# A change to a kernel

A Trainium2 kernel in raw Bass. Each change is traced through the code before it is run; then its result is given, and at the end why.

## The inputs

From the reference program:

~~~python
D_MODEL = 2048
BATCH = 1
SEQ = 256
DEPTH = 2
DEC_BATCH = 8
DEC_SEQ = 4
PAST_LEN = 1024
PAGE_SIZE = 128
N_A_LAYERS = (DEPTH + 1) // 2
N_C_LAYERS = DEPTH // 2
CONV_W = 4
GDN_HEADS = 8
GDN_DK = 128
GDN_DV = 128
GDN_QK = GDN_HEADS * GDN_DK
GDN_WIDTH = GDN_HEADS * GDN_DV
GDN_QKV = 2 * GDN_QK + GDN_WIDTH
GDN_CHUNK = 64
LRU_WIDTH = D_MODEL // 2
LRU_BLOCKS = 8
LRU_BW = LRU_WIDTH // LRU_BLOCKS
LRU_C = 8.0
IN_A = GDN_QKV + GDN_WIDTH + 2 * GDN_HEADS + 2 * LRU_WIDTH
MIX_A = GDN_WIDTH + LRU_WIDTH
MLA_HEADS = 16
Q_LORA = 512
KV_LORA = 512
QK_NOPE = 128
QK_ROPE = 64
V_HEAD = 128
IN_C = Q_LORA + KV_LORA + QK_ROPE
MLA_SCALE = (QK_NOPE + QK_ROPE) ** -0.5
ROPE_BASE = 10000.0
Q_BLOCK = 128
D_FF = 4 * D_MODEL
PLE_DIM = 256
EPS = 1e-6
kernel_name = 'hybrid_gdn_rglru_mla_decoder_step'
~~~

## The kernel

This version passes the check below. Parts that the changes do not touch are left out, as marked.

~~~python
import numpy as np
from contextlib import ExitStack
import concourse.bass as bass
from concourse import mybir
F32 = mybir.dt.float32
F32R = mybir.dt.float32r
I32 = mybir.dt.int32
ALU = mybir.AluOpType
ACT = mybir.ActivationFunctionType
AX = mybir.AxisListType
ds = bass.ds
D_MODEL, SEQ, BS, TS = 2048, 256, 8, 4
NS = BS * TS
NT = SEQ + NS
DEPTH, PLE = 2, 256
HG, DK = 8, 128
QKV, LRU = 3 * HG * DK, 1024
KT = D_MODEL // 128
HM, NOPE, ROPE, VH = 16, 128, 64, 128
# ... lines 20 to 23 left out
EPS = 1e-6
MLA_SCALE = (NOPE + ROPE) ** -0.5
# ... lines 26 to 29 left out
C_MIX, C_FFN, C_FIN, C_CONV = 0, 32, 64, 80
# ... lines 31 to 34 left out
S_QKV = 0
# ... lines 36 to 43 left out
S_INC = S_GATE0 + 16
# ... lines 45 to 52 left out
def constants():
# ... lines 54 to 65 left out
    own = np.zeros((128, BS), f)
# ... lines 67 to 73 left out
    c0 = np.concatenate([lev.reshape(128, -1), up, up_s, own, sel, keep], axis=1)
# ... lines 75 to 78 left out
    half = ROPE // 2
# ... lines 80 to 88 left out
    c1 = np.concatenate([cm3, new, np.cos(ang).astype(f), np.sin(ang).astype(f), rot], axis=1)
# ... lines 90 to 113 left out
    def after(self, ins):
        ins.then_inc(self.sem, 1)
        self.n += 1
        value = self.n
        for t, per in self.turns:
            value = value + t * per
        self.eng.wait_ge(self.sem, value)
# ... lines 121 to 133 left out
        self.nc, self.at = nc, start
# ... lines 135 to 140 left out
def semaphores(nc, ctx, m):
    def sem(name):
        return ctx.enter_context(nc.semaphore(name))
    def sems(names):
        return [sem(name) for name in names.split()]
    m.l_id, m.l_par, m.l_x, m.l_hist, m.l_ab, m.l_pg = sems(
        "l_id l_par l_x l_hist l_ab l_pg")
    m.l_c0, m.l_c1, m.l_p, m.o_cs, m.o_lru = sems(
        "l_c0 l_c1 l_p o_cs o_lru")
    m.o_c, m.o_y, m.wh_done = sems(
        "o_c o_y wh_done")
    m.split_done, m.slot_used, m.act_own, m.dve_own, m.pool_own, m.ones_set = sems(
        "split_done slot_used act_own dve_own pool_own ones_set")
    m.x_tr, m.h_ready, m.fh_done, m.fl_done, m.ss_done, m.ss_mm = sems(
        "x_tr h_ready fh_done fl_done ss_done ss_mm")
    m.r_inv, m.r_ready, m.pre_ready, m.pre_saved, m.hist_in, m.conv_done = sems(
        "r_inv r_ready pre_ready pre_saved hist_in conv_done")
    m.conv_act, m.z_raw, m.z_act, m.ly_raw, m.ly_act, m.gate_mm = sems(
        "conv_act z_raw z_act ly_raw ly_act gate_mm")
    m.gate_act, m.mixh_done, m.mixl_done, m.head_end, m.g_stage, m.g_eb = sems(
        "gate_act mixh_done mixl_done head_end g_stage g_eb")
    m.g_diff, m.g_dec, m.g_row, m.g_tr, m.g_gram, m.g_bt1 = sems(
        "g_diff g_dec g_row g_tr g_gram g_bt1")
    m.g_t1, m.g_lt, m.g_q, m.g_qc, m.g_tb, m.g_inv = sems(
        "g_t1 g_lt g_q g_qc g_tb g_inv")
    m.g_v0, m.g_vn0, m.g_xs, m.g_xt, m.g_xtr, m.g_s1 = sems(
        "g_v0 g_vn0 g_xs g_xt g_xtr g_s1")
    m.g_s1c, m.g_x1, m.g_v1, m.g_vn1, m.g_rs, m.g_vs = sems(
        "g_s1c g_x1 g_v1 g_vn1 g_rs g_vs")
    m.g_vns, m.g_vm, m.g_s2, m.g_o, m.g_ds, m.s2_done = sems(
        "g_vns g_vm g_s2 g_o g_ds s2_done")
    m.s8_done, m.u_done, m.fuh_done, m.fu_done, m.p_tr, m.pt_done = sems(
        "s8_done u_done fuh_done fu_done p_tr pt_done")
    m.ph_done, m.pl_done, m.ple_mm, m.ple_ev, m.gt_raw, m.gt_act = sems(
        "ph_done pl_done ple_mm ple_ev gt_raw gt_act")
    m.c_raw, m.uq_ev, m.kv_t, m.kv_tc, m.kv_k, m.kv_q = sems(
        "c_raw uq_ev kv_t kv_tc kv_k kv_q")
    m.kv_ev, m.l_ov, m.pa_s, m.pa_m, m.pa_e, m.pa_p = sems(
        "kv_ev l_ov pa_s pa_m pa_e pa_p")
    m.pa_t, m.pa_tc, m.pa_o, m.patt_out, m.sa_q = sems(
        "pa_t pa_tc pa_o patt_out sa_q")
    m.sa_ta, m.sa_tb, m.sa_tk, m.sa_ac, m.sa_bc, m.sa_kpc = sems(
        "sa_ta sa_tb sa_tk sa_ac sa_bc sa_kpc")
# ... lines 184 to 191 stand in the diff
        m.eg_done = m.kde_done = m.on_sq = m.on_rt = m.c_sq = m.c_rt = m.cqh_done = m.ckh_done = m.ckn_done = sem("act_steps")
    m.par_done = m.lam_abs = m.hist_done = m.ba_done = m.csr_done = m.lm_done = m.lt_done = \
        m.lo_done = m.ob_done = m.lrow_done = m.l2_inv = m.l2_ref = m.l2_done = m.beta_done = m.a_abs = m.gc_done = \
        m.dl_done = m.nbg_done = m.scal_done = m.on_inv = m.on_ref = m.og_done = m.kpr_done = m.c_inv = \
        m.cn_done = m.cql_done = m.kpe_done = m.ckl_done = m.ctok_done = m.qp_done = sem("dve_steps")
    m.g_bb, m.g_kd = sems("g_bb g_kd")
    m.sv_done, m.atth_done, m.attl_done = sems("sv_done atth_done attl_done")
    m.r_done = sem("r_done")
    m.sa_r, m.sa_av, m.sa_at = sems("sa_r sa_av sa_at")
    m.cache_full = [sem(f"cache_full{i}") for i in range(4)]
    m.w_full = [sem(f"w_full{i}") for i in range(4)]
    m.s8_full, m.o_s2, m.o_s8 = ([sem(f"{n}{i}") for i in range(2)] for n in ("s8_full", "o_s2", "o_s8"))
    m.gw_full = [sem(f"gw_full{i}") for i in range(2)]
def memory(nc, ctx):
# ... lines 206 to 208 left out
    def at(name, offset, shape, dt=F32):
        return nc.alloc_sbuf_tensor_at(name, [128] + shape, dt, offset=offset)
    K = 1024
# ... lines 212 to 214 left out
    m.Wh = at("Wh", o + 32 * K, [2, 2048], F32R)
    m.Wl = at("Wl", o + 48 * K, [2, 2048], F32R)
    o += 64 * K
    T1 = NT * 4
    R = KT * T1
    m.hT = at("hT", o, [KT, NT])
    oA, oB = o + R, o + 3 * R
    oAl, oBl = oA + R, oB + R
    m.Ah, m.Al = at("Ah", oA, [KT, NT], F32R), at("Al", oAl, [KT, NT], F32R)
# ... lines 224 to 227 left out
    m.ones = at("ones", o + 1024, [128])
    m.par = at("par", o + 1536, [320])
    o += 1536 + 1280
    oR = o
    m.rB = at("rB", o, [NT])
    m.ssacc = at("ssacc", o + T1, [2, NT])
# ... lines 234 to 261 left out
    m.cst0 = at("cst0", oBl + 2 * K, [NC0])
# ... lines 263 to 265 left out
    m.sqg = at("sqg", oA, [16, NT])
    m.scal = at("scal", oB, [HG, 12])
    m.rs16, m.ms16, m.nf16 = (at(n, oB + 512 + i * T1, [NT]) for i, n in enumerate(("rs16", "ms16", "nf16")))
    m.g = []
    rest = Row(nc, oAl)
    for x, start in enumerate((oX, oA)):
# ... lines 272 to 275 left out
        g.TT, g.Qs, g.Bt = p.next(f"TT{x}", [2, 2, 128]), p.next(f"Qs{x}", [2, 128]), p.next(f"Bt{x}", [2, 128])
# ... lines 277 to 280 left out
        assert p.at <= start + 16 * T1
# ... lines 282 to 284 left out
    assert rest.at <= oAl + 16 * T1
    o = oL
    m.u = at("u", o, [2, NT])
    m.usq = at("usq", o + 2 * T1, [2, NT])
    m.gt = at("gt", o + 4 * T1, [2, NT])
    m.ptok = at("ptok", o + 6 * T1, [3, PLE])
    m.pTh = at("pTh", o + 6 * T1 + 3072, [2, NT], F32R)
# ... lines 292 to 297 stand in the diff
    m.cqh = at("cqh", o, [4, NT], F32R)
    m.cql = at("cql", o + 4 * T1, [4, NT], F32R)
    m.c = at("c", o + 8 * T1, [8, NT])
    m.qlat = at("qlat", o, [4, BS, HM, TS])
# ... lines 302 to 304 left out
    o += 16 * T1
    m.kpR = at("kpR", oA + 17 * T1, [NT])
    m.kpe = at("kpe", o, [NT])
    o += T1
    m.ckh = at("ckh", o, [4, NT], F32R)
    m.ckl = at("ckl", o + 4 * T1, [4, NT], F32R)
# ... lines 311 to 315 left out
    o += 8 * T1
    m.qn = at("qn", o, [HM, NT])
    m.qp = at("qp", o + HM * T1, [8, NT])
    o -= 2 * K
    m.ckT = at("ckT", o, [4, PAST])
    m.kpT = at("kpT", o + 16 * K, [PAST])
    m.accT = at("accT", o + 20 * K, [4, HM, NS])
    assert o + 20 * K + 8192 <= end, (o + 20 * K + 8192, end)
    m.sc8 = at("sc8", oR, [PAST + NS])
    m.csq = at("csq", oA, [8, NT])
    m.rtmp = at("rtmp", oA, [8, NT])
    m.rc, m.msc, m.nfc = (at(n, oA + i * T1, [2, NT]) for i, n in ((8, "rc"), (18, "msc"), (20, "nfc")))
    m.ctok = at("ctok", oA + 10 * T1, [3, 576])
    m.kno = at("kno", oA, [2, 2, SEQ])
# ... lines 330 to 342 left out
    m.ps = ctx.enter_context(nc.psum_tensor("ps", [128, 8, 512], F32))
# ... lines 344 to 359 left out
def sync_program(sp, m, a):
    def load(S, i, it, src, view=None):
        j = ring(S, i)
        if not (isinstance(it, int) and S + i + 4 * it < 4):
            sp.wait_ge(m.split_done, it * 4 + (S + i - 3))
        dst = m.W[:, j, :].rearrange("p (k n) -> p k n", k=8) if view is None else view(m.W[:, j, :])
        sp.dma_start(dst, src).then_inc(m.w_full[j], 16)
    def k16(S, w, col0, count, it0=0, rows=None, first=0):
        wv = w.rearrange("(k p) n -> p k n", p=128)
        def turn(t):
            for i in range(4):
                r = slice(8 * (i % 2), 8 * (i % 2) + 8) if rows is None else ds(rows + 8 * (i % 2), 8)
                load(S, i, it0 + t, wv[:, r, ds(t * 512 + (col0 + 256 * (i // 2)), 256)])
        for t in range(first):
            turn(t)
        with sp.Fori(abs(first), count) as t:
            turn(t)
    def small(dst, src, s):
        sp.dma_start(dst, src).then_inc(s, 16)
# ... lines 379 to 400 left out
    k16(S_QKV, w, 0, 6, first=1)
    k16(S_Z, w, QKV, 2)
    wv = w.rearrange("(k p) n -> p k n", p=128)
    c0 = QKV + HG * DK
# ... lines 405 to 437 left out
    def heads(t):
        for x, g in enumerate(m.g):
            if not isinstance(t, int):
                sp.wait_ge(m.o_s8[x], 16 * t)
                sp.wait_ge(m.o_s2[x], 16 * t)
            sp.dma_start(g.S8[:], st[:, :, ds(2 * t + x, 1), :].rearrange("k b h v -> k b (h v)")
                         ).then_inc(m.s8_full[x], 16)
        for x, g in enumerate(m.g):
            sp.wait_ge(m.s2_done, 2 * t + (x + 1))
            sp.dma_start(a["gdn_p"][0, 0, ds(2 * t + x, 1), :, :].rearrange("h k v -> (h k) v"), g.S2[:]
                         ).then_inc(m.o_s2[x], 16)
        for x, g in enumerate(m.g):
            sp.wait_ge(m.s8_done, 2 * t + (x + 1))
            sp.dma_start(so[:, :, ds(2 * t + x, 1), :].rearrange("k b h v -> k b (h v)"), g.S8[:]
                         ).then_inc(m.o_s8[x], 16)
# ... lines 453 to 507 left out
    small(a["ckv_p"][0, 0].rearrange("(c p) n -> p c n", p=128), m.ctok[:, 0:2, 0:512], m.o_c)
    small(a["ckv_s"][0].rearrange("b t n -> (b t) n"), m.ctok[0:NS, 2, 0:512], m.o_c)
    small(a["kpe_p"][0, 0].rearrange("(c p) n -> p c n", p=128), m.ctok[:, 0:2, 512:576], m.o_c)
    small(a["kpe_s"][0].rearrange("b t n -> (b t) n"), m.ctok[0:NS, 2, 512:576], m.o_c)
# ... lines 512 to 527 left out
    sp.wait_ge(m.spv_mm, 3)
    for k in range(4):
        sp.dma_start(m.wov[:, k, :].rearrange("p (h n) -> p h n", h=HM), wk4[:, k, :, 1, :]).then_inc(m.l_ov, 16)
    for i in range(4):
        if i not in first[:2]:
# ... lines 533 to 542 stand in the diff
    for n in pages:
        full = m.cache_full[2 * (p % 2) + n // 4]
        for x in range(2):
            at = (2 * p + x) * NPG + n
            page = sp.value_load(m.pgs[0:1, at:at + 1], min_val=0, max_val=ck.shape[0] - 1)
# ... lines 548 to 551 left out
def tensor_program(pe, m):
    mm, tr = pe_matmul(m), pe_transpose(m)
    ps = m.ps
    TOK = ((0, 128, 0), (128, 128, 1), (256, NS, 2))
    def products(out, wh, wl, xh, xl, start, stop):
        mm(out, wh, xh, start, False)
        mm(out, wh, xl, False, False)
        return mm(out, wl, xh, False, stop)
    def slot_parts(S, i, k):
# ... lines 561 to 567 stand in the diff
                i = 2 * u + half
                wh, wl = slot_parts(S, i, 8)
# ... lines 570 to 579 stand in the diff
                last.then_inc(m.slot_used, 1)
    def m_x(X, kt):
        return X[:, kt, :]
    def one_tile(S, Xh, Xl, x_ready, X0, width, cols):
        b = 2 * (S // 2 % 2)
        for half in range(2):
            j = ring(S, half) % 2
            wh, wl = (x[:, j, 0:8 * width].rearrange("p (k c) -> p k c", k=8) for x in (m.Wh, m.Wl))
            pe.wait_ge(m.split_done, S + half + 1)
            for k in range(8):
                kt = 8 * half + k
                if kt % 2 == 0 and x_ready is not None:
                    pe.wait_ge(x_ready, X0 + (kt // 2 + 1))
                last = products(ps[0:cols, b, 0:NT], wh[:, k, 0:cols], wl[:, k, 0:cols], m_x(Xh, kt), m_x(Xl, kt),
                                kt == 0, kt == 15)
            last.then_inc(m.slot_used, 1)
    def norm_sum(n):
        pe.wait_ge(m.ss_done, 8 * n + 8)
        if n:
            pe.wait_ge(m.r_inv, n)
        mm(ps[:, 7, 0:NT], m.ones[:], m.ssacc[:, 0, :], True, False)
        mm(ps[:, 7, 0:NT], m.ones[:], m.ssacc[:, 1, :], False, True).then_inc(m.ss_mm, 1)
    pe.wait_ge(m.l_id, 16)
    pe.wait_ge(m.l_par, 16 * 13)
    at = 0
    for g, rows in enumerate((80, 96, 73, 64)):
        last = tr(ps[:, 4, at:at + rows], m.prow[0:rows, g, :], rows)
# ... lines 607 to 609 left out
    for n in range(8):
        if n >= 2:
            pe.wait_ge(m.h_ready, n - 1)
        for i in range(2):
            b, d = 2 * (n % 2) + i, 2 * n + i
            for c in range(2):
                tr(ps[:, b, 128 * c:128 * c + 128], m.xtok[:, c, 128 * d:128 * d + 128], 128)
            last = tr(ps[:, b, 256:NT], m.xstok[0:NS, 128 * d:128 * d + 128], NS)
        last.then_inc(m.x_tr, 1)
    pe.wait_ge(m.l_hist, 32)
    for k in range(32):
        last = tr(ps[:, 5 + k // 16, 24 * (k % 16):24 * (k % 16) + 24], m.hrow[0:24, 128 * k:128 * k + 128], 24)
    last.then_inc(m.hist_tr, 1)
# ... lines 623 to 629 stand in the diff
        k16(S_Z, t, *A, None, 0)
    one_tile(S_BA, *A, None, 0, 64, 40)
    for S in (S_LX, S_LY):
        with pe.Fori(0, 2) as t:
            k16(S, t, *A, None, 0)
    pe.wait_ge(m.pre_saved, 16)
    for g in range(2):
        if g:
            pe.wait_ge(m.csr_done, BASE["csr_done"] + 1)
        for k in range(16):
            last = tr(ps[0:27, 4 + k // 4, 128 * (k % 4):128 * (k % 4) + 128], m.cs[:, 16 * g + k, :], 128)
# ... lines 641 to 656 left out
    tr(ps[0:72, 4, 0:128], m.lo[:], 128).then_inc(m.lo_tr, 1)
    sel = m.cst0[:, NC0 - NT - 4 * HG:NC0 - NT]
# ... lines 659 to 680 left out
        for c0, n, c in TOK:
# ... lines 682 to 684 left out
    def heads(t):
# ... lines 686 to 702 left out
        for x, b, g, q, k, v in both:
# ... lines 704 to 707 left out
            tr(ps[0:NS, b + 1, 0:NS], g.Bts[0:NS, :], NS).then_inc(m.g_t1, 1)
# ... lines 709 to 735 left out
        for x, b, g, q, k, v in both:
# ... lines 737 to 740 left out
            tr(ps[0:NS, b + 1, 384:512], g.XT[:], 128).then_inc(m.g_xtr, 1)
# ... lines 742 to 761 left out
    with pe.Fori(0, HG // 2) as t:
        heads(t)
    pe.wait_ge(m.head_end, HG + 2)
    pe.wait_ge(m.on_sq, BASE["on_sq"] + 1)
    head_sums(HG).then_inc(m.on_sum, 1)
    pe.wait_ge(m.on_ref, BASE["on_ref"] + 1)
    for h in range(HG):
        last = to_all(m.rs16[0:8, :], h)
    last.then_inc(m.on_mm, 1)
    pe.wait_ge(m.og_done, BASE["og_done"] + 1)
# ... lines 772 to 779 stand in the diff
            k16(S, t + 4, *Y, m.fu_done, U0)
        with pe.Fori(1, 4) as c:
            with pe.Fori(0, 4) as t:
                k16(S, c * 8 + t, *X, None, 0)
            with pe.Fori(0, 4) as t:
                k16(S, c * 8 + t + 4, *Y, m.fu_done, c * 8 + U0)
        pe.wait_ge(m.l_p, 32 * layer + 32)
        for d in range(2):
            for c in range(2):
                tr(ps[:, 4 + d, 128 * c:128 * c + 128], m.ptok[:, c, 128 * d:128 * d + 128], 128)
            last = tr(ps[:, 4 + d, 256:NT], m.ptok[0:NS, 2, 128 * d:128 * d + 128], NS)
        last.then_inc(m.p_tr, 1)
        pe.wait_ge(m.pl_done, layer + 1)
        pe.wait_ge(m.h_ready, 24 * layer + 24)
        for i in range(2):
            wh, wl = slot_parts(S_P, i, 2)
            pe.wait_ge(m.split_done, S_P + i + 1)
            for n in range(4):
                q = 4 * i + n
                b = 2 * ((S_P // 2 + n) % 2)
                if q >= 2:
                    pe.wait_ge(m.ple_ev, 8 * layer + q - 1)
                for o in range(2):
                    c0 = 256 * n + 128 * o
                    for k in range(2):
                        last = products(ps[:, b + o, 0:NT], wh[:, k, c0:c0 + 128], wl[:, k, c0:c0 + 128],
# ... lines 806 to 815 stand in the diff
        pe.wait_ge(m.c_sq, BASE["c_sq"] + g + 1)
        for k in range(4):
            last = mm(ps[:, 4 + g, 0:NT], m.ones[:], m.csq[:, 4 * g + k, :], k == 0, k == 3)
        last.then_inc(m.c_mm, 1)
# ... lines 820 to 825 left out
    for c0, n, c in TOK:
        for k in range(4):
            last = tr(ps[0:n, (0, 1, 2)[c], 128 * k:128 * k + 128], m.c[:, 4 + k, c0:c0 + n], 128)
        last.then_inc(m.ctok_tr, 1)
    for c0, n, c in TOK:
        last = tr(ps[0:n, 7, 64 * c:64 * c + 64], m.kpe[0:64, c0:c0 + n], 64)
# ... lines 832 to 847 left out
        last = mm(ps[:, k, 0:NT], ROT, m.qp[:, k, :], True, True)
# ... lines 849 to 928 left out
    def cache_t(p, pages):
        both = m.CK[2 * (p % 2)], m.CK[2 * (p % 2) + 1]
        for n in pages:
            if n % 4 == 0:
                pe.wait_ge(m.cache_full[2 * (p % 2) + n // 4], 256 * (p // 2) + 256)
            for x, (ck, done) in enumerate(zip(both, (m.sa_ta, m.sa_tb))):
# ... lines 935 to 940 left out
                last.then_inc(done, 1)
# ... lines 942 to 973 left out
    def probs_t(p):
        pe.wait_ge(m.sa_e, p + 1)
        for half, done in enumerate((m.sa_pt, m.sa_pt2)):
# ... lines 977 to 980 left out
            last.then_inc(done, 1)
# ... lines 982 to 1025 left out
    pe.wait_ge(m.sv_done, 1)
    for g in range(4):
        last = tr(ps[:, 5, 128 * g:128 * g + 128], m.acc[:, 128 * g:128 * g + 128], 128)
    last.then_inc(m.ov_tr, 1)
    pe.wait_ge(m.attl_done, 5)
# ... lines 1031 to 1045 stand in the diff
            x = x.rearrange("p a n -> p (a n)")
        return m.nc.tensor.matmul(out, w, x, start=start, stop=stop)
    return mm
def pe_transpose(m):
    def tr(out, x, rows):
        return m.nc.tensor.transpose(out, x, m.ident[0:x.shape[0], 0:x.shape[0]])
    return tr
def split_value(S, i, it):
    return 16 * ((S + i) // 4 + 1) + it * 16
def scalar_program(act, m):
    ps = m.ps
    A = m.nc.scalar.activation
    own = Own(act, m.act_own)
    def split(S, i, it):
        s = S + i
        j = ring(S, i)
        act.wait_ge(m.w_full[j], split_value(S, i, it))
        if not (isinstance(it, int) and s + 4 * it < 2):
            act.wait_ge(m.slot_used, it * 4 + (s - 1))
        for w, x in pieces(s + 4 * it if isinstance(it, int) else -1, m.W[:, j, :], m.Wh[:, j % 2, :]):
            last = A(x, w, ACT.Copy)
        last.then_inc(m.wh_done, 1)
    def k16(S, it, evac, more=True):
        for u in range(2):
            if more or u == 0:
                split(S, 2 * u + 2, it)
                split(S, 2 * u + 3, it)
            if evac:
                evac(u)
    def f_round(n, F, gcol, Xh):
        act.wait_ge(m.h_ready, n + (8 * F + 1))
# ... lines 1077 to 1080 left out
    def root(n):
        act.wait_ge(m.r_inv, n + 1)
        A(m.rB[:], m.rB[:], ACT.Sqrt).then_inc(m.r_ready, 1)
    act.wait_ge(m.l_id, 16)
    A(m.identr[:], m.ident[:], ACT.Copy).then_inc(m.identr_set, 1)
# ... lines 1086 to 1116 left out
    def gated(x, func, raw, done):
        def turn(t):
            def evac(u):
                act.wait_ge(raw, t * 2 + (u + 1))
                A(x[:, ds(t * 4 + 2 * u, 2), :], x[:, ds(t * 4 + 2 * u, 2), :], func).then_inc(done, 1)
# ... lines 1122 to 1142 left out
    act.wait_ge(m.o_cs, 64)
# ... lines 1144 to 1147 left out
    A(m.lt[:], m.lt[:], ACT.Sqrt).then_inc(m.lroot_done, 1)
    act.wait_ge(m.ob_done, BASE["ob_done"] + 1)
    A(m.Bh[:, 8:16, :], m.la[:], ACT.Copy).then_inc(m.mixh_done, 1)
# ... lines 1151 to 1154 left out
    A(m.rs16[0:16, :], m.rs16[0:16, :], ACT.Sqrt).then_inc(m.l2_rt, 1)
    act.wait_ge(m.ba_done, BASE["ba_done"] + 1)
    A(m.betaR[0:8, :], m.betaR[0:8, :], ACT.Exp, scale=-1.0).then_inc(m.beta_e, 1)
# ... lines 1158 to 1167 left out
    def heads(t):
# ... lines 1169 to 1173 left out
        for x, b, g in both:
            act.wait_ge(m.g_row, 2 * t + (x + 1))
            act.wait_ge(m.g_tr, 2 * t + (x + 1))
            for c, n in ((0, 128), (1, 128), (2, NS)):
                last = A(g.kd[0:n, c, :], ps[0:n, b, 128 * c:128 * c + 128], ACT.Copy,
                         scale=g.sc1[0:n, 6 + c:7 + c])
# ... lines 1180 to 1185 left out
        for x, b, g in both:
            act.wait_ge(m.g_v0, 2 * t + (x + 1))
            A(g.vn[:, 0, :], ps[:, b, 0:128], ACT.Copy).then_inc(m.g_vn0, 1)
        for x, b, g in both:
            act.wait_ge(m.g_xs, 2 * t + (x + 1))
            old = ps[:, b + 3, 64:128].rearrange("p (b a t) -> p b a t", b=BS, a=2)
            A(g.XT[:].rearrange("p (b t) -> p b t", b=BS), old[:, :, 0, :], ACT.Copy).then_inc(m.g_xt, 1)
            A(g.oS[:].rearrange("p (b t) -> p b t", b=BS), old[:, :, 1, :], ACT.Copy)
        for x, b, g in both:
            act.wait_ge(m.g_s1, 2 * t + (x + 1))
            A(g.S1[:], ps[:, b, 128:256], ACT.Copy).then_inc(m.g_s1c, 1)
        for x, b, g in both:
            act.wait_ge(m.g_v1, 2 * t + (x + 1))
            A(g.vn[:, 1, :], ps[:, b + 2, 128:256], ACT.Copy).then_inc(m.g_vn1, 1)
            act.wait_ge(m.g_vs, 2 * t + (x + 1))
            A(g.vn[0:NS, 2, :], ps[0:NS, b + 3, 384:512], ACT.Copy).then_inc(m.g_vns, 1)
    with act.Fori(0, HG // 2) as t:
        heads(t)
    act.wait_ge(m.head_end, HG + 2)
    A(m.sqg[:, 0:8, :], m.conv[:, 0:8, :], ACT.Square).then_inc(m.on_sq, 1)
    act.wait_ge(m.on_inv, BASE["on_inv"] + 1)
    A(m.rs16[0:8, :], m.rs16[0:8, :], ACT.Sqrt).then_inc(m.on_rt, 1)
    act.wait_ge(m.og_done, BASE["og_done"] + 1)
    act.wait_ge(m.o_lru, 32)
    A(m.Bh[:, 0:8, :], m.conv[:, 0:8, :], ACT.Copy).then_inc(m.mixh_done, 1)
    for x in range(2):
        act.wait_ge(m.o_s2[x], 16 * HG // 2)
        act.wait_ge(m.o_s8[x], 16 * HG // 2)
# ... lines 1214 to 1219 stand in the diff
                act.wait_ge(m.u_done, c * 8 + t * 2 + (32 * layer + u + 1))
                own.after(A(m.usq[:], m.u[:], ACT.Square))
                A(Yh[:, ds(t * 4 + 2 * u, 2), :], m.usq[:], ACT.Copy).then_inc(m.fuh_done, 1)
            return evac
# ... lines 1224 to 1229 left out
        with act.Fori(0, 4) as t:
            k16(S, t + 28, lambda u: f_round(t * 2 + u, F, None, Xh))
        act.wait_ge(m.pt_done, layer + 1)
        A(m.pTh[:], m.usq[:], ACT.Copy).then_inc(m.ph_done, 1)
        split(S_P, 2, 0)
        split(S_P, 3, 0)
        def gate(t, last):
            def evac(u):
                n = t * 2 + u
                act.wait_ge(m.gt_raw, n + (8 * layer + 1))
# ... lines 1240 to 1250 stand in the diff
        k16(S_INC, t, None)
    split(S_KPE, 2, 0)
    split(S_KPE, 3, 0)
    act.wait_ge(m.c_raw, 4)
# ... lines 1255 to 1257 left out
    A(m.rc[:], m.rc[:], ACT.Sqrt).then_inc(m.c_rt, 1)
    act.wait_ge(m.cn_done, BASE["cn_done"] + 1)
    A(m.cqh[:], m.c[:, 0:4, :], ACT.Copy).then_inc(m.cqh_done, 1)
    A(m.ckh[:], m.c[:, 4:8, :], ACT.Copy).then_inc(m.ckh_done, 1)
    for i in range(8):
        split(S_UQ, i + 2, 0)
    for i in range(HM // 2 + 2):
        if i < HM // 2:
            act.wait_ge(m.kv_t, i + 1)
            A(m.wukT[:], ps[:, 0:2, :], ACT.Copy).then_inc(m.kv_tc, 1)
        if 1 <= i < HM // 2 - 1:
            split(S_UKV, i + 1, 0)
        if i >= 2:
            act.wait_ge(m.pa_o, i - 1)
            A(m.att[:, 2 * i - 4:2 * i - 2, 0:SEQ], ps[:, 7, :].rearrange("p (h n) -> p h n", h=2), ACT.Copy
              ).then_inc(m.patt_out, 1)
        if 1 <= i <= HM // 2:
            for u in range(2):
                act.wait_ge(m.pa_m, 2 * i - 1 + u)
                for g, (c0, c1) in enumerate(((0, 128), (128, 384))):
                    w = m.mx2[:, 2 * u + g, :]
                    last = A(m.sc2[:, u, c0:c1], m.sc2[:, u, c0:c1], ACT.Exp, bias=w[:, 1:2], scale=MLA_SCALE,
                             accum_out=w[:, 2:3])
                last.then_inc(m.pa_e, 1)
            if i == HM // 2:
                act.wait_ge(m.o_c, 64)
                act.wait_ge(m.ckn_tr, BASE["ckn_tr"] + 1)
                A(m.ckn[0:NS, :], ps[0:NS, 2, :], ACT.Copy).then_inc(m.ckn_done, 1)
            for u in range(2):
                act.wait_ge(m.pa_t, 2 * i - 1 + u)
                A(m.PT2[:, u, :], ps[:, 5 + u, 0:384], ACT.Copy).then_inc(m.pa_tc, 1)
    def keys_t(p, pages):
        for n in pages:
            act.wait_ge(m.sa_ta, 8 * p + n + 1)
            A(m.ckTs[0][:, :, 128 * n:128 * n + 128], ps[:, 3 + 2 * n % 3, :].rearrange("p (k n) -> p k n", k=4),
              ACT.Copy).then_inc(m.sa_ac, 1)
    keys_t(0, range(8))
    for p in range(BS // 2):
# ... lines 1296 to 1300 left out
        A(m.sc8[:, 0:PAST], ps[:, 0:2, :].rearrange("p b n -> p (b n)"), ACT.Exp, bias=w[:, 2:3],
          scale=MLA_SCALE, accum_out=w[:, 3:4])
        A(m.sc8[:, PAST:], m.nsc[:], ACT.Exp, bias=w[:, 2:3], scale=MLA_SCALE, accum_out=w[:, 4:5]
# ... lines 1304 to 1307 left out
        A(m.PT[:, 0:4, :].rearrange("p n r -> p (n r)"), ps[:, 0, :], ACT.Copy).then_inc(m.sa_ptc, 1)
# ... lines 1309 to 1312 left out
        A(m.acc[:], ps[:, 7, :], ACT.Copy, scale=w[:, 6:7]).then_inc(m.sa_av, 1)
        if more:
            keys_t(p + 1, range(4, 8))
    for g in range(4):
        A(m.Ah[:, 4 * g:4 * g + 4, 0:SEQ], m.att[:, 4 * g:4 * g + 4, 0:SEQ], ACT.Copy).then_inc(m.atth_done, 1)
        if g == 1:
            act.wait_ge(m.ov_mm, BASE["ov_mm"] + 1)
            A(m.acc[:], ps[:, 4, :], ACT.Copy).then_inc(m.sv_done, 1)
    act.wait_ge(m.ov_tr, BASE["ov_tr"] + 1)
    A(m.Ah[:, :, SEQ:NT], ps[:, 5, :].rearrange("p (h t) -> p h t", h=HM), ACT.Copy).then_inc(m.atth_done, 1)
    split(S_WO, 0, 0)
    split(S_WO, 1, 0)
    with act.Fori(0, 4) as t:
# ... lines 1326 to 1336 stand in the diff
    own = Own(dve, m.dve_own)
    TT, TS2, STT = V.tensor_tensor, V.tensor_scalar, V.scalar_tensor_tensor
    MUL, ADD, SUB, MAX = ALU.mult, ALU.add, ALU.subtract, ALU.max
    def f(x):
# ... lines 1341 to 1343 left out
    def split(S, i, it):
        j = ring(S, i)
        dve.wait_ge(m.wh_done, it * 4 + (S + i + 1))
        parts = [pieces(S + i + 4 * it if isinstance(it, int) else -1, m.W[:, j, :], x[:, j % 2, :])
# ... lines 1348 to 1351 left out
    def k16(S, it, evac, more=True, between=None):
        for u in range(2):
            if more or u == 0:
                split(S, 2 * u + 2, it)
                split(S, 2 * u + 3, it)
            if between is not None:
                between(u)
            dve.wait_ge(m.slot_used, it * 4 + (S + 2 * u + 2))
            b = 2 * ((S // 2 + u) % 2)
            evac(u, ps[:, b:b + 2, 0:NT])
    def f_low(n, F, gcol, Xh, Xl):
        dve.wait_ge(m.fh_done, n + (8 * F + 1))
        if gcol is None:
            last = TT(Xl[:, ds(n * 2, 2), :], m.hT[:, ds(n * 2, 2), :], f(Xh[:, ds(n * 2, 2), :]), SUB)
# ... lines 1366 to 1369 left out
        last.then_inc(m.fl_done, 1)
    def add_to_h(n, x):
        TT(m.hT[:, ds(n * 2, 2), :], m.hT[:, ds(n * 2, 2), :], x, ADD).then_inc(m.h_ready, 1)
    def norm(n):
        dve.wait_ge(m.ss_mm, n + 1)
        ms = m.ssacc[:, 0, :]
        own.after(TS2(ms, ps[:, 7, 0:NT], 1.0 / D_MODEL, EPS, MUL, ADD))
        V.reciprocal(m.rB[:], ms).then_inc(m.r_inv, 1)
        dve.wait_ge(m.r_ready, n + 1)
        newton(m.rB[:], ms, m.ssacc[:, 1, :])
        TT(m.rB[:], m.rB[:], m.ssacc[:, 1, :], MUL).then_inc(m.r_done, 1)
        dve.wait_ge(m.r_done, n + 1)
    def newton(r, x, factor):
        own.after(TT(factor, r, r, MUL))
        own.after(TT(factor, factor, x, MUL))
        own.after(TS2(factor, factor, -0.5, 1.5, MUL, ADD))
    dve.sem_inc(m.head_end, 2)
    dve.wait_ge(m.par_tr, BASE["par_tr"] + 1)
    V.tensor_copy(m.par[:, 0:NPAR], ps[:, 4, 0:NPAR]).then_inc(m.par_done, 1)
# ... lines 1389 to 1395 left out
    for n in range(8):
        dve.wait_ge(m.x_tr, n + 1)
        b = 2 * (n % 2)
        V.tensor_copy(m.hT[:, 2 * n:2 * n + 2, :], ps[:, b:b + 2, 0:NT]).then_inc(m.h_ready, 1)
# ... lines 1400 to 1435 left out
        own.loop(count, 6, turn, first=first)
        taps(2 * count + n - 1, 1, 4 * count - 2, col, tap)
    k16(S_QKV, 0, conv(0), between=lambda u: taps(0, 0, 0, C_CONV, 24) if u else None)
    k16(S_QKV, 1, conv(2), between=lambda u: taps(1 + u, 1 - u, 2 + 2 * u, C_CONV, 24))
    conv_section(S_QKV, 2, 6, 0, C_CONV, 24)
    def scaled(dst, sem):
        def turn(t):
            def evac(u, x):
                TT(dst[:, ds(t * 4 + 2 * u, 2), :], x, over(m.rB[:], 2), MUL).then_inc(sem, 1)
# ... lines 1445 to 1454 left out
    TT(m.gR[0:8, :], ps[32:40, b, 0:NT], m.rB[32:40, :], MUL).then_inc(m.ba_done, 1)
    k16(S_LX, 0, conv(12), between=lambda u: taps(12, 0, 0, C_LCONV, 8) if u else None)
    k16(S_LX, 1, conv(14), between=lambda u: taps(13 + u, 1 - u, 2 * u + 2, C_LCONV, 8))
# ... lines 1458 to 1471 left out
    STT(m.lt[:], m.lm[:, 0], 1.0, m.lt[:], ADD, MUL).then_inc(m.lt_done, 1)
# ... lines 1473 to 1478 left out
    before = m.par[:, C_H0:C_H0 + 64].rearrange("p (b k) -> p k b", k=8)
# ... lines 1480 to 1482 left out
        before = row(hs, t)
# ... lines 1484 to 1493 left out
    V.reciprocal(m.rs16[0:16, :], m.ms16[0:16, :]).then_inc(m.l2_inv, 1)
# ... lines 1495 to 1497 left out
    STT(m.rs16[0:16, :], m.rs16[0:16, :], qsc, m.nf16[0:16, :], MUL, MUL).then_inc(m.l2_ref, 1)
# ... lines 1499 to 1505 left out
    V.reciprocal(be, be).then_inc(m.beta_done, 1)
# ... lines 1507 to 1509 left out
    STT(e, g_, -1.0, g_, MUL, MAX).then_inc(m.a_abs, 1)
# ... lines 1511 to 1514 left out
    V.tensor_tensor_scan(gc, m.cst0[0:8, NC0 - NT:NC0], g_, 0.0, MUL, ADD).then_inc(m.gc_done, 1)
    dve.wait_ge(m.gc_done, BASE["gc_done"] + 1)
    for c0, c1, n in ((0, SEQ, CHUNK), (SEQ, NT, TS)):
        x = gc[:, c0:c1].rearrange("p (c n) -> p c n", n=n)
        end = x[:, :, n - 1:n].to_broadcast([8, (c1 - c0) // n, n])
        last = TT(e[:, c0:c1].rearrange("p (c n) -> p c n", n=n), end, x, SUB)
# ... lines 1521 to 1523 left out
    STT(g_, g_, -1.0, be, MUL, MUL).then_inc(m.nbg_done, 1)
# ... lines 1525 to 1529 left out
        last = V.tensor_copy(sc[0:n, :, c, :], pv[0:n, :, c, :])
# ... lines 1531 to 1536 left out
    def heads(t):
# ... lines 1538 to 1541 left out
        for x, b, g, _ in each():
            dve.wait_ge(m.head_end, 2 * t + (x + 1))
            V.tensor_copy(g.sc1[:], m.scal[:, ds(2 * t + x, 1), :].rearrange("p h q -> p (h q)"))
            TS2(g.rows[0:8, :, :], m.bg[0:8, :, :], m.ident[0:8, ds(2 * t + x, 1)], None, MUL).then_inc(m.g_row, 1)
# ... lines 1546 to 1596 left out
        for x, b, g, (beta, nbg, kde, gcs) in each():
# ... lines 1598 to 1600 left out
            STT(g.R1[:], ps[:, b + 2, 0:128], nbg[1], g.vb[:, 1, :], MUL, ADD).then_inc(m.g_rs, 1)
        for x, b, g, _ in each():
            dve.wait_ge(m.g_s2, 2 * t + (x + 1))
            STT(g.S2[:], g.S1[:], g.Eb[:, SEQ - 1:SEQ], ps[:, b, 256:384], MUL, ADD).then_inc(m.s2_done, 1)
# ... lines 1605 to 1607 left out
        for x, b, g, _ in each():
# ... lines 1609 to 1614 left out
            TT(s8, s8, ps[:, b + 2:b + 4, :].rearrange("p b n -> p (b n)"), ADD).then_inc(m.s8_done, 1)
# ... lines 1616 to 1620 left out
    V.reciprocal(m.rs16[0:8, :], m.ms16[0:8, :]).then_inc(m.on_inv, 1)
# ... lines 1622 to 1628 left out
    STT(o, o, m.par[:, C_GN:C_GN + 1], m.z[:], MUL, MUL).then_inc(m.og_done, 1)
# ... lines 1630 to 1642 left out
    def mlp(layer, S, S_P, S_G, X, Y, F):
        def up(c, t):
            def evac(u, x):
                n = t * 2 + u
                STT(m.u[:], x, 0.0, over(m.rB[:], 2), MAX, MUL).then_inc(m.u_done, 1)
                dve.wait_ge(m.fuh_done, c * 8 + n + (32 * layer + 1))
# ... lines 1649 to 1665 left out
        dve.wait_ge(m.p_tr, layer + 1)
        V.tensor_copy(m.usq[:], ps[:, 4:6, 0:NT]).then_inc(m.pt_done, 1)
        dve.wait_ge(m.ph_done, layer + 1)
        TT(m.pTl[:], m.usq[:], f(m.pTh[:]), SUB).then_inc(m.pl_done, 1)
        for i in range(2):
            for n in range(4):
                if n < 3:
                    dve.wait_ge(m.ple_mm, 6 * layer + 3 * i + n + 1)
# ... lines 1674 to 1678 left out
        dve.wait_ge(m.ple_ev, 8 * layer + 8)
        def gate(t):
            def evac(u, x):
                n = t * 2 + u
                dve.wait_ge(m.h_ready, n + 8 * (F + 1))
                V.tensor_copy(m.gt[:], x).then_inc(m.gt_raw, 1)
                dve.wait_ge(m.gt_act, n + (8 * layer + 1))
                own.after(TT(m.gt[:], m.gt[:], m.ple[:, ds(n * 2, 2), :], MUL))
                add_to_h(n, m.gt[:])
                if layer == 0:
                    f_low(n, F + 1, C_MIX + 16, *Y)
            return evac
# ... lines 1691 to 1702 left out
    TT(m.kpR[:], ps[:, 2 * (S_KPE // 2 % 2), 0:NT], m.rB[:], MUL).then_inc(m.kpr_done, 1)
    for g in range(2):
        dve.wait_ge(m.c_mm, BASE["c_mm"] + g + 1)
        last = TS2(m.msc[:, g, :], ps[:, 4 + g, 0:NT], 1.0 / QLORA, EPS, MUL, ADD)
    own.after(last)
    V.reciprocal(m.rc[:], m.msc[:]).then_inc(m.c_inv, 1)
# ... lines 1709 to 1713 left out
        last = TT(x, x, over(m.rc[:, g, :], 4), MUL)
    own.after(last)
    TT(m.c[:], m.c[:], m.par[:, C_QN:C_QN + 8].unsqueeze(2).to_broadcast([128, 8, NT]), MUL).then_inc(m.cn_done, 1)
# ... lines 1717 to 1725 left out
    TT(m.kpe[:], m.kpe[:], m.rtmp[:, 0, :], ADD).then_inc(m.kpe_done, 1)
# ... lines 1727 to 1743 left out
    TT(m.qp[:], m.qp[:], m.rtmp[:], ADD).then_inc(m.qp_done, 1)
# ... lines 1745 to 1775 left out
        for half in range(2):
# ... lines 1777 to 1789 left out
    for p in range(BS // 2):
# ... lines 1791 to 1794 left out
        for x in range(2):
            r, c0 = slice(64 * x, 64 * x + 64), NS - TS - 4 * (2 * p + x)
            last = TT(m.nsc[r, :], ps[r, 2, 0:NS], new[r, c0:c0 + NS], ADD)
        own.after(last)
        own.after(V.reduce_max(w[:, 1:2], m.nsc[:], AX.X))
        own.after(TT(w[:, 0:1], w[:, 0:1], w[:, 1:2], MAX))
        TS2(w[:, 2:3], w[:, 0:1], -MLA_SCALE, None, MUL).then_inc(m.sa_m, 1)
# ... lines 1802 to 1804 left out
        own.after(TT(w[:, 5:6], w[:, 3:4], w[:, 4:5], ADD))
        V.reciprocal(w[:, 6:7], w[:, 5:6]).then_inc(m.sa_r, 1)
# ... lines 1807 to 1812 left out
        at = ps[:, 2, :].rearrange("p (k x h t) -> p k x h t", k=4, x=2, h=HM)
# ... lines 1814 to 1824 left out
    split(S_WO, 0, 0)
    split(S_WO, 1, 0)
    res = residual(4, C_FFN + 16, m.Bh, m.Bl)
    with dve.Fori(0, 4) as t:
# ... lines 1829 to 1838 stand in the diff
    MUL, ADD = ALU.mult, ALU.add
    def squares(n, F):
        if n:
            g.wait_ge(m.r_done, n)
        own.after(G.memset(m.ssacc[:], 0.0))
        def tiles(t):
            g.wait_ge(m.h_ready, t + (8 * F + 1))
            x = m.hT[:, ds(t * 2, 2), :]
            own.after(G.tensor_tensor(m.sqt[:], x, x, MUL))
            G.tensor_tensor(m.ssacc[:], m.ssacc[:], m.sqt[:], ADD).then_inc(m.ss_done, 1)
            g.wait_ge(m.ss_done, t + (8 * n + 1))
        own.loop(8, 1, tiles)
    G.memset(m.ones[:], 1.0).then_inc(m.ones_set, 1)
    G.memset(m.pre[:, :, :, 0:3], 0.0)
    squares(0, 0)
    g.wait_ge(m.hist_done, BASE["hist_done"] + 1)
    def conv(n, tile):
        for u in range(2):
# ... lines 1857 to 1860 left out
            G.tensor_copy(rows[:, :, :, 0:3], x).then_inc(m.hist_in, 1)
            g.wait_ge(m.pre_ready, n + (u + 1))
            out = m.cs[:, ds(tile + 2 * u, 2), :]
            G.tensor_copy(out[:, :, 0:3], m.pre[:, u, :, SEQ:SEQ + 3])
            G.tensor_copy(out[:, :, 3:27].rearrange("p i (b w) -> p i b w", w=3), rows[:, :, :, 4:7]
# ... lines 1866 to 1869 left out
    with g.Fori(0, 2) as t:
        conv(t * 2 + 12, t * 4 + 24)
    squares(1, 1)
    squares(2, 3)
# ... lines 1874 to 1879 stand in the diff
        block = ctx.enter_context(nc.Block())
        @block.sync
        def _(sp):
            sync_program(sp, m, a)
# ... lines 1884 to 1895 left out
_OUTS = [("y_prompt", (1, SEQ, D_MODEL)), ("y_sample", (BS, TS, D_MODEL)), ("gdn_p", (1, 1, HG, DK, DK)),
         ("gdn_s", (1, BS, HG, DK, DK)), ("gdn_conv_p", (1, 1, 3, QKV)), ("gdn_conv_s", (1, BS, 3, QKV)),
# ... lines 1898 to 1900 left out
def kernel(**inputs):
# ... lines 1902 to 1904 left out
    ident, c0, c1 = constants()
    arrays, aps = {}, {}
    for name, x in [*inputs.items(), ("ident", ident), ("cst0", c0), ("cst1", c1)]:
# ... lines 1908 to 1915 left out
~~~

## The check

Each version is built for the chip and then run in the instruction-level simulator with its race detector on. The run must end, and the outputs must be finite and agree with the reference within bounds. A version can fail by a data race, a semaphore race, a deadlock, NaN or inf, wrong values, a read of memory that it has not written, or a refusal by the build. The simulator fills memory that was never written with NaN and refuses most reads of bytes that still belong to an earlier tile.

## Change 1, to the kernel above

~~~diff
--- before.py
+++ after.py
@@ -184,8 +184,9 @@
     m.sa_s, m.sa_nt, m.sa_m, m.sa_e, m.sa_pt, m.sa_ptc = sems(
         "sa_s sa_nt sa_m sa_e sa_pt sa_ptc")
     m.sa_pt2, m.spv_mm, m.sa_acc = sems("sa_pt2 spv_mm sa_acc")
-    m.yn_done, m.y_tr, m.y_done = sems(
-        "yn_done y_tr y_done")
+    m.hg_done, m.y_tr, m.y_ev, m.yr_mm, m.yr_inv, m.yr_rt, m.yr_done = sems(
+        "hg_done y_tr y_ev yr_mm yr_inv yr_rt yr_done")
+    m.y_act, m.y_dve, m.y_pool = sems("y_act y_dve y_pool")
     m.par_tr = m.hist_tr = m.cs_tr = m.lo_tr = m.l2_sum = m.l2_mm = m.scal_tr = m.on_sum = m.on_mm = m.c_mm = \
         m.kp_rot = m.ctok_tr = m.qp_rot = m.ckn_tr = m.ov_mm = m.ov_tr = sem("pe_steps")
     m.identr_set = m.lam_ln = m.lat_done = m.lroot_done = m.l2_sq = m.l2_rt = m.beta_e = m.a_ln = \
@@ -292,6 +293,8 @@
     m.pTl = at("pTl", o + 8 * T1 + 3072, [2, NT], F32R)
     m.ple = at("ple", o + 10 * T1 + 3072, [KT, NT])
     m.ytok = at("ytok", oA, [3, D_MODEL])
+    m.hg = at("hg", oA + 24 * K, [2, 2, NT])
+    m.yr, m.yms, m.ynf = (at(n, oA + 24 * K + 4 * T1 + 32 * i, [3]) for i, n in enumerate(("yr", "yms", "ynf")))
     o = oL
     m.cst1 = at("cst1", o, [NC1])
     o += (NC1 * 4 + 31) // 32 * 32
@@ -533,10 +536,14 @@
             out_w(i)
     k16(S_WO, wo, 0, 4, first=-1)
     mlp_and_inputs(1, S_FFN1, S_PLE1, S_GATE1)
-    sp.wait_ge(m.y_done, 12)
-    small(a["y_prompt"][0].rearrange("(c p) n -> p c n", p=128), m.ytok[:, 0:2, :], m.o_y)
+    yp = a["y_prompt"][0].rearrange("(c p) n -> p c n", p=128)
+    for i, half in enumerate((slice(0, 1024), slice(1024, 2048))):
+        for c, done in enumerate((m.y_act, m.y_dve)):
+            sp.wait_ge(done, i + 1)
+            small(yp[:, c, half], m.ytok[:, c, half], m.o_y)
+    sp.wait_ge(m.y_pool, 1)
     small(a["y_sample"].rearrange("b t n -> (b t) n"), m.ytok[0:NS, 2, :], m.o_y)
-    for s, n in ((m.o_cs, 4), (m.o_lru, 2), *((s, HG // 2) for s in (*m.o_s2, *m.o_s8)), (m.o_c, 4), (m.o_y, 2)):
+    for s, n in ((m.o_cs, 4), (m.o_lru, 2), *((s, HG // 2) for s in (*m.o_s2, *m.o_s8)), (m.o_c, 4), (m.o_y, 5)):
         sp.wait_ge(s, 16 * n)
 def cache_pages(sp, m, a, p, pages):
     ck, kp = a["cache_ckv"][0], a["cache_kpe"][0]
@@ -561,7 +568,7 @@
         j = ring(S, i) % 2
         n = 2048 // k
         return m.Wh[:, j, :].rearrange("p (k n) -> p k n", n=n), m.Wl[:, j, :].rearrange("p (k n) -> p k n", n=n)
-    def k16(S, it, Xh, Xl, x_ready, X0, norm=None):
+    def k16(S, it, Xh, Xl, x_ready, X0, insert={}):
         for u in range(2):
             b = 2 * ((S // 2 + u) % 2)
             for half in range(2):
@@ -570,10 +577,10 @@
                 pe.wait_ge(m.split_done, it * 4 + (S + i + 1))
                 for k in range(8):
                     kt = 8 * half + k
+                    if 16 * u + kt in insert:
+                        insert[16 * u + kt]()
                     if kt % 2 == 0 and x_ready is not None:
                         pe.wait_ge(x_ready, X0 + (kt // 2 + 1))
-                    if norm is not None and u == 0 and kt == 5:
-                        norm_sum(norm)
                     for n in range(2):
                         last = products(ps[:, b + n, 0:NT], wh[:, k, 128 * n:128 * n + 128],
                                         wl[:, k, 128 * n:128 * n + 128], m_x(Xh, kt), m_x(Xl, kt), kt == 0, kt == 15)
@@ -623,7 +630,7 @@
     pe.wait_ge(m.ones_set, 1)
     pe.wait_ge(m.h_ready, 8)
     A, B = (m.Ah, m.Al), (m.Bh, m.Bl)
-    k16(S_QKV, 0, *A, m.fl_done, 0, norm=0)
+    k16(S_QKV, 0, *A, m.fl_done, 0, insert={5: lambda: norm_sum(0)})
     with pe.Fori(1, 6) as t:
         k16(S_QKV, t, *A, None, 0)
     with pe.Fori(0, 2) as t:
@@ -772,8 +779,17 @@
     pe.wait_ge(m.mixl_done, 2)
     with pe.Fori(0, 4) as t:
         k16(S_OUT, t, *B, None, 0)
+    def y_tiles(n):
+        pe.wait_ge(m.hg_done, n + 1)
+        if n >= 2 and n % 2 == 0:
+            pe.wait_ge(m.y_ev, n // 2)
+        for c0, cn, c in TOK:
+            for i in range(2):
+                at = 256 * (n % 2) + 128 * i
+                last = tr(ps[0:cn, 4 + c, at:at + 128], m.hg[:, n % 2, i, c0:c0 + cn], 128)
+        last.then_inc(m.y_tr, 1)
     def mlp(layer, S, S_P, S_G, X, Y, X0, U0):
-        k16(S, 0, *X, m.fl_done, X0, norm=1 + 2 * layer)
+        k16(S, 0, *X, m.fl_done, X0, insert={5: lambda: norm_sum(1 + 2 * layer)})
         with pe.Fori(1, 4) as t:
             k16(S, t, *X, None, 0)
         with pe.Fori(0, 4) as t:
@@ -806,10 +822,14 @@
                                         m.pTh[:, k, :], m.pTl[:, k, :], k == 0, k == 1)
                 last.then_inc(m.slot_used if n == 3 else m.ple_mm, 1)
         pe.wait_ge(m.ple_ev, 8 * layer + 8)
-        with pe.Fori(0, 4) as t:
-            k16(S_G, t, *X, m.fl_done, X0 + 8)
+        if layer == 0:
+            with pe.Fori(0, 4) as t:
+                k16(S_G, t, *X, m.fl_done, X0 + 8)
+        for t in range(4 * layer):
+            k16(S_G, t, *X, m.fl_done, X0 + 8, insert={
+                8: lambda: y_tiles(2 * t - 1) if t else None, 24: lambda: y_tiles(2 * t)})
     mlp(0, S_FFN0, S_PLE0, S_GATE0, A, B, 8, 0)
-    k16(S_INC, 0, *B, m.fl_done, 24, norm=2)
+    k16(S_INC, 0, *B, m.fl_done, 24, insert={5: lambda: norm_sum(2)})
     k16(S_INC, 1, *B, None, 0)
     one_tile(S_KPE, *B, None, 0, 128, 128)
     for g in range(2):
@@ -1031,15 +1051,12 @@
     with pe.Fori(0, 4) as t:
         k16(S_WO, t, *A, None, 0)
     mlp(1, S_FFN1, S_PLE1, S_GATE1, B, A, 32, 32)
-    norm_sum(4)
-    for g in range(4):
-        pe.wait_ge(m.yn_done, 4 * g + 4)
-        if g >= 2:
-            pe.wait_ge(m.y_done, 3 * g - 3)
-        for c0, n, c in TOK:
-            for k in range(4):
-                last = tr(ps[0:n, 3 * (g % 2) + c, 128 * k:128 * k + 128], m.hT[:, 4 * g + k, c0:c0 + n], 128)
-            last.then_inc(m.y_tr, 1)
+    y_tiles(7)
+    pe.wait_ge(m.ss_done, 40)
+    for c0, n, c in TOK:
+        for i in range(2):
+            last = mm(ps[0:n, 7, 2 * c:2 * c + 2], m.ssacc[:, i, c0:c0 + n], m.ones[:, 0:2], i == 0, i == 1)
+    last.then_inc(m.yr_mm, 1)
 def pe_matmul(m):
     def mm(out, w, x, start, stop):
         if len(x.shape) == 3 and x.shape[1] == 1:
@@ -1214,6 +1231,18 @@
     with act.Fori(0, 4) as t:
         k16(S_OUT, t, lambda u: f_round(t * 2 + u, 1, C_FFN, m.Ah))
     root(1)
+    def final_gain(n):
+        act.wait_ge(m.h_ready, 48 + n + 1)
+        if n >= 2:
+            act.wait_ge(m.y_tr, n - 1)
+        for i in range(2):
+            d = 2 * n + i
+            last = A(m.hg[:, n % 2, i, :], m.hT[:, d, :], ACT.Copy, scale=m.par[:, C_FIN + d:C_FIN + d + 1])
+        last.then_inc(m.hg_done, 1)
+    def y_columns(g):
+        act.wait_ge(m.y_tr, 2 * g + 2)
+        A(m.ytok[:, 0:2, 512 * g:512 * g + 512], ps[:, 4:6, :], ACT.Copy)
+        A(m.ytok[0:NS, 2, 512 * g:512 * g + 512], ps[0:NS, 6, :], ACT.Copy).then_inc(m.y_ev, 1)
     def mlp(layer, S, S_P, S_G, Xh, Yh, F):
         def up(c, t):
             def evac(u):
@@ -1240,11 +1269,16 @@
                 A(m.gt[:], m.gt[:], ACT.Sigmoid).then_inc(m.gt_act, 1)
                 if layer == 0:
                     f_round(n, F + 1, C_MIX + 16, Yh)
+                    return
+                if n and n % 2 == 0:
+                    y_columns(n // 2 - 1)
+                final_gain(n)
             k16(S_G, t, evac, more=not last)
-        with act.Fori(0, 3 + (layer == 0)) as t:
-            gate(t, False)
-        if layer:
-            gate(3, True)
+        if layer == 0:
+            with act.Fori(0, 4) as t:
+                gate(t, False)
+        for t in range(4 * layer):
+            gate(t, t == 3)
     mlp(0, S_FFN0, S_PLE0, S_GATE0, m.Ah, m.Bh, 2)
     root(2)
     for t in range(2):
@@ -1326,11 +1360,17 @@
         k16(S_WO, t, lambda u: f_round(t * 2 + u, 4, C_FFN + 16, m.Bh))
     root(3)
     mlp(1, S_FFN1, S_PLE1, S_GATE1, m.Bh, m.Ah, 5)
-    root(4)
-    for g in range(4):
-        for c, n in ((0, 128), (1, 128), (2, NS)):
-            act.wait_ge(m.y_tr, 3 * g + c + 1)
-            A(m.ytok[0:n, c, 512 * g:512 * g + 512], ps[0:n, 3 * (g % 2) + c, :], ACT.Copy).then_inc(m.y_done, 1)
+    A(m.ynf[:], m.ones[:, 0:3], ACT.Sqrt)
+    act.wait_ge(m.yr_inv, 1)
+    A(m.yr[:], m.yr[:], ACT.Sqrt).then_inc(m.yr_rt, 1)
+    act.wait_ge(m.yr_done, 1)
+    for c0, c1 in ((0, 1024), (1024, 1536)):
+        last = A(m.ytok[:, 0, c0:c1], m.ytok[:, 0, c0:c1], ACT.Copy, scale=m.yr[:, 0:1])
+        if c0 == 0:
+            last.then_inc(m.y_act, 1)
+    act.wait_ge(m.y_tr, 8)
+    A(m.ytok[:, 0, 1536:2048], ps[:, 4, :], ACT.Copy, scale=m.yr[:, 0:1]).then_inc(m.y_act, 1)
+    A(m.ytok[0:NS, 2, 1536:2048], ps[0:NS, 6, :], ACT.Copy).then_inc(m.y_ev, 1)
 def vector_program(dve, m):
     ps = m.ps
     V = m.nc.vector
@@ -1829,10 +1869,23 @@
         k16(S_WO, t, res(t))
     norm(3)
     mlp(1, S_FFN1, S_PLE1, S_GATE1, (m.Bh, m.Bl), (m.Ah, m.Al), 5)
-    norm(4)
-    for k in range(KT):
-        STT(m.hT[:, k, :], m.hT[:, k, :], m.par[:, C_FIN + k:C_FIN + k + 1], m.rB[:], MUL, MUL
-            ).then_inc(m.yn_done, 1)
+    dve.wait_ge(m.u_done, 64)
+    own.after(V.memset(m.yms[:], 1.0))
+    dve.wait_ge(m.yr_mm, 1)
+    TS2(m.yms[:, 0:2], ps[:, 7, 0:4].rearrange("p (c k) -> p c k", k=2)[:, :, 0], 1.0 / D_MODEL, EPS, MUL, ADD)
+    own.after(TS2(m.yms[0:NS, 2:3], ps[0:NS, 7, 4:5], 1.0 / D_MODEL, EPS, MUL, ADD))
+    V.reciprocal(m.yr[:], m.yms[:]).then_inc(m.yr_inv, 1)
+    dve.wait_ge(m.yr_rt, 1)
+    newton(m.yr[:], m.yms[:], m.ynf[:])
+    TT(m.yr[:], m.yr[:], m.ynf[:], MUL).then_inc(m.yr_done, 1)
+    dve.wait_ge(m.yr_done, 1)
+    dve.wait_ge(m.y_ev, 3)
+    for c0, c1 in ((0, 1024), (1024, 1536)):
+        last = TS2(m.ytok[:, 1, c0:c1], m.ytok[:, 1, c0:c1], m.yr[:, 1:2], None, MUL)
+        if c0 == 0:
+            last.then_inc(m.y_dve, 1)
+    dve.wait_ge(m.y_tr, 8)
+    TS2(m.ytok[:, 1, 1536:2048], ps[:, 5, :], m.yr[:, 1:2], None, MUL).then_inc(m.y_dve, 1)
 def gpsimd_program(g, m):
     G = m.nc.gpsimd
     own = Own(g, m.pool_own)
@@ -1874,6 +1927,9 @@
     g.wait_ge(m.sa_acc, 4)
     squares(3, 4)
     squares(4, 6)
+    g.wait_ge(m.yr_done, 1)
+    g.wait_ge(m.y_ev, 4)
+    G.tensor_scalar(m.ytok[0:NS, 2, :], m.ytok[0:NS, 2, :], m.yr[0:NS, 2:3], None, MUL).then_inc(m.y_pool, 1)
 def trunk(nc, a):
     with ExitStack() as ctx:
         m = memory(nc, ctx)
~~~

### Trace

1. The hunks in order.
- `semaphores`: `yn_done`, `y_done` go; `hg_done y_ev yr_mm yr_inv yr_rt yr_done y_act y_dve y_pool` come.
- `memory`: `hg` [2,2,288], `yr`/`yms`/`ynf` [3], from oA+24K.
- `sync_program`: four prompt stores plus one sample store; `o_y` count 2 to 5.
- PE `k16`: `norm=` becomes an `insert` dict; two callers changed.
- PE `y_tiles`: banks 4-6, `hg`, `y_tr`. Layer 1's gate loop is unrolled with inserts.
- PE tail: `y_tiles(7)`, then token sums into bank 7.
- ACT: `final_gain`, `y_columns`; gate unrolled for layer 1; new tail.
- DVE: `norm(4)` and gains replaced by `yms`/`yr` work and prompt chunk 1.
- Pool: scales the sample rows.

2. Semaphore count. Three leave and ten come, a growth of 7. Adding the printed names gives about 149 before and 156 after, under the 256 the Trainium skill gives. No printed line still uses `yn_done` or `y_done`.

3. Memory. T1 = 288*4 = 1152 and R = 16*1152 = 18432. `ytok` takes 3*2048*4 = 24576 bytes from oA. `hg` takes 2*2*288*4 = 4608, ending at 29184 = 24K + 4*T1. `yr`, `yms`, `ynf` sit at 29184, 29216, 29248, 12 bytes each. Ah and Al end at 36864, where Bh begins. No overlap among the new names.

4. Does anything still read A when these are written? In layer 1, `mlp(1, ..., B, A, 32, 32)` makes Y = A; A is last read by the down products, while the gate reads X = B. `final_gain(0)` waits `h_ready` 49, given by DVE after the gate's first PE group, which follows every A product on PE. DVE's `yms` memset follows its own `slot_used` waits for the gate. Closed.

5. `insert` for the norms: key 5 equals 16*0+5, so `u == 0, kt == 5` as before. It now runs before the `x_ready` wait of the same kt; for kt = 5 there is none (odd). Equivalent.

6. Could the gate loops deadlock? Turn 0: PE does u=0; at key 8 the lambda returns None. ACT evac n=0: sigmoid, `final_gain(0)` waits `h_ready` 49; DVE's add for n=0 needs only `gt_act`. At key 24 (u=1, half 1), `y_tiles(0)` waits `hg_done` 1. ACT did `split(2)`, `split(3)` before evac(0), so PE reaches key 24. ACT's later `split(5)` needs slot i=3 finished, which needs `hg_done` 1, already given by then.
Turn 1: at key 8 `y_tiles(1)` waits `hg_done` 2, from evac n=1 of turn 0. That needs DVE's add after PE's turn 0, and splits 4 and 5 came before evac(1). `final_gain(1)` has no `y_tr` wait. Evac n=2: `y_columns(0)` waits `y_tr` 2, met at key 8; `final_gain(2)` waits `y_tr` 1. Key 24: `y_tiles(2)` waits `hg_done` 3 and `y_ev` 1.
Turn 3: key 8 `y_tiles(5)` needs `hg_done` 6; n=6 does `y_columns(2)` on `y_tr` 6 and `final_gain(6)` on `y_tr` 5; key 24 `y_tiles(6)` needs `y_ev` 3. n=7: `final_gain(7)` waits `y_tr` 6. Tail `y_tiles(7)` needs `hg_done` 8. Every wait is fed by an earlier step.

7. `hg` double buffer. `final_gain(n)` overwrites half n%2 only after `y_tr` n-1, meaning tiles 0..n-2 are read. The increment is on the last transpose, and the Trainium skill says matmuls complete in program order. Closed.

8. PSUM banks 4-6. Does ACT read a bank while PE writes it? `y_columns(g)` reads after `y_tr` 2g+2; the next writer is `y_tiles(2g+2)`, which waits `y_ev` g+1, attached to the second of ACT's two copies, and the Trainium skill makes ScalarE's queue strict FIFO. Products use banks 0-3. The earlier user of 4 and 5, the PLE transposes, is read by DVE before `pt_done`, then `ph_done`, `pl_done`, which PE waits. Column order is 256*n+128*i = 128*d, and 512*g holds n = 2g, 2g+1. The open accumulation groups are in other banks, so a transpose cannot clear their bits.

9. Bank 7 sums. `mm(ps[0:n, 7, 2c:2c+2], ssacc[:, i, c0:c0+n], ones[:, 0:2])` has K=128, M=n, N=2: the sum over partitions per token. i=0 starts and i=1 ends; each group closes before the next clears bits, and clearing leaves data. `ss_done` 40 is 8*5, all of `squares(4, 6)`, whose waits run 49..56. Does DVE's norm(3) read of bank 7 precede? `norm(3)` comes before the layer 1 `u_done`, which leads to the `fu_done` waits on PE. Closed.

10. Should the sum also wait on ssacc being reused? `squares(4)` waits `r_done` 4 before its memset; norms 0..3 give 4. No norm(4) now exists, and no printed wait wants five.

11. DVE row scale. `u_done` 64 is 32+24+8, reachable. Memset of `yms` is followed by `own.after`; `yms[:, 0:2]` takes bank-7 columns 0 and 2 (all 128 rows written), `yms[0:NS, 2:3]` column 4. Rows 32 and up of column 2 stay 1.0, so no unwritten bytes. `reciprocal` fills `yr`; ACT takes the root after `yr_inv`; DVE waits `yr_rt`. Newton's factor `ynf` is also written by ACT's early `Sqrt` of ones; ACT's later `yr_rt` orders it first. Final multiply, then `wait_ge(m.yr_done, 1)` before use as a pointer scalar. All single-PSUM-input forms.

12. ACT tail. It rescales `ytok[:, 0, 0:1536]`, which ACT itself wrote: does a wait cover that? `y_tiles(6)` waits `y_ev` 3, then `yr_mm`, DVE's `yr_inv`, ACT's wait. The chain closes it. The last columns come from bank 4 after `y_tr` 8; at the same time DVE reads bank 5, so no shared bank. Sample columns come from bank 6 rows 0:32 unscaled, giving `y_ev` 4.

13. DVE chunk 1 waits `y_ev` 3 before its in-place scaling of 0:1536, and `y_tr` 8 before bank 5. Pool waits `yr_done` and `y_ev` 4, then scales all 2048 sample columns once, in SBUF only, with a [32,1] scalar. No engine scales any element twice: chunk 0 by ACT, chunk 1 by DVE, chunk 2 by Pool.

14. Stores. `y_act` and `y_dve` each reach 1 after columns 0:1024 and 2 after the rest; the 1024:1536 instruction has no increment but precedes the second one on an in-order queue. Five stores increment `o_y` to 80, and the closing wait is 16*5. One engine increments each of these semaphores.

15. Unrolled indices. Layer 1's gate now passes Python ints to ACT `split`; `pieces` gets a large index instead of -1. Its body is left out; the earlier `gate(3, True)` passed such an int too. The `slot_used` and `w_full` values are the same arithmetic. Lambdas use `t` within their own turn.

16. The riskiest access is ACT's reading of banks 4-6 beside PE's transposes, closed by `pe.wait_ge(m.y_ev, n // 2)` and `act.wait_ge(m.y_tr, 2 * g + 2)`. Next is the in-place rescale of step 12. The mathematics equals the old order of gain and norm. No fault was found, so the forecast is a pass, with some doubt left for the unseen `pieces`.

Verdict before the run: it passes the check (chance of passing: 86 in 100).

### Result

The version passed the check. It also gave the right result on a Trainium2 chip.

## Why change 1 passed

A near version failed with a data race:

~~~text
RaceCondition: Single-core race (core 0)
WRITE(yr_154) without proper synchronization with prior op READ(yr_154) which is Activation instruction #988, but this WRITE is only synchronized with Activation instructions through #987.
Prior Instruction I-4074 : ACT Activation wait:S[yr_set]>=1 out=[dt.float32@ynf_156_set:[[3, 128], [1, 3]]] in=[dt.float32@yr_154_set:[[3, 128], [1, 3]], 0, 1, 0] func=ActivationFunctionType.Sqrt 
Current Instruction I-6624 : DVE Reciprocal wait:S[yr_set]>=1 out=[dt.float32@yr_154_set:[[3, 128], [1, 3]]] in=[dt.float32@yms_155_set:[[3, 128], [1, 3]]]  update:S[yr_inv]++1
~~~

From that version to this one (the hunks that bear on the fault; 5 others are left out):

~~~diff
--- before.py
+++ after.py
@@ -1360,6 +1361,5 @@
     root(3)
     mlp(1, S_FFN1, S_PLE1, S_GATE1, m.Bh, m.Ah, 5)
-    act.wait_ge(m.yr_set, 1)
-    A(m.ynf[:], m.yr[:], ACT.Sqrt)
+    A(m.ynf[:], m.ones[:, 0:3], ACT.Sqrt)
     act.wait_ge(m.yr_inv, 1)
     A(m.yr[:], m.yr[:], ACT.Sqrt).then_inc(m.yr_rt, 1)
@@ -1870,11 +1870,9 @@
     norm(3)
     mlp(1, S_FFN1, S_PLE1, S_GATE1, (m.Bh, m.Bl), (m.Ah, m.Al), 5)
-    dve.wait_ge(m.y_tr, 1)
-    V.memset(m.yr[:], 1.0).then_inc(m.yr_set, 1)
+    dve.wait_ge(m.u_done, 64)
     own.after(V.memset(m.yms[:], 1.0))
     dve.wait_ge(m.yr_mm, 1)
     TS2(m.yms[:, 0:2], ps[:, 7, 0:4].rearrange("p (c k) -> p c k", k=2)[:, :, 0], 1.0 / D_MODEL, EPS, MUL, ADD)
     own.after(TS2(m.yms[0:NS, 2:3], ps[0:NS, 7, 4:5], 1.0 / D_MODEL, EPS, MUL, ADD))
-    dve.wait_ge(m.yr_set, 1)
     V.reciprocal(m.yr[:], m.yms[:]).then_inc(m.yr_inv, 1)
     dve.wait_ge(m.yr_rt, 1)
~~~

The change adds a three-element ACT `Sqrt` whose result is never used: `newton` overwrites `ynf` first with `TT(factor, r, r, MUL)`. It likely serves to bring in the Sqrt table early. Its input is what could most easily break.

Here it is `A(m.ynf[:], m.ones[:, 0:3], ACT.Sqrt)`. `ones` is set once by Pool, so the read races with no later printed write. The write of `ynf` precedes DVE's use of it, because DVE waits `yr_rt`, which a later ACT instruction increments.

In the near version that Sqrt read `yr` after `act.wait_ge(m.yr_set, 1)`. DVE filled `yr` by memset, which raised `yr_set`, and waited on the same `yr_set` before `V.reciprocal(m.yr[:], m.yms[:])`. That wait is met by DVE's own increment and says nothing of ACT's read. The message names this pair: I-4074 reading `yr_154` and I-6624 writing it, ordered only through Activation #987 while the read is #988.

The deciding rule is that a write must be synchronized with the other engine's earlier read of the same bytes, not only with that engine's instructions before the read; it comes from the message and the code. The passing version removes the memset of `yr` and the read, so `yr` is first written by the reciprocal, and ACT's root waits `yr_inv`.

The trace in hindsight. Step 11 decided it: ACT's early write of `ynf` is ordered before `newton` by `yr_rt`, and `yr` is read only after DVE fills it. It noted `Sqrt` "of ones" without testing the read side, the very place where the near version broke; step 16 ranked other accesses riskier.

Step 6 has a false phrase: the add "needs only `gt_act`". The printed evac also waits `h_ready`, 48 for n = 0, and DVE's `k16` waits `slot_used` before it; both are met earlier, so the order stands.

Two small counts are also false. Step 1 says "two callers changed", but the diff changes three calls that passed `norm=`: `S_QKV`, the one in `mlp`, and `S_INC`. Step 2 says "Three leave and ten come", but `y_tr` stays, so two leave and nine come; the growth of 7 holds. Neither bears on the verdict. These counts agree on recounting: 149 and 156 semaphores, `hg` ending at 29184, `u_done` 64. Step 15 rested on the left-out `pieces`; the pass settles that doubt.

To carry over. When a change adds a throwaway activation on one engine, check that the later writer of its input waits on something after that read, and not on a semaphore that the writer itself raised; a constant input avoids the question.
